# Two-layer hybrid sequence-mixing trunk with adaptive modulation, layer norm and feed-forward

A Trainium2 kernel in raw Bass, and a series of changes to it. Each change is traced through the code, then its result is given.

The kernel runs `DEPTH` = 2 layers over 256 rows of width 2048 that stay in `X`. Each layer has 25 passes of 16 weight units. SP loads a unit into one of eight `RAW` slots, ACT copies it into one of four `WH` slots (`hi_split`), DVE writes the remainder to `WL` (`lo_split`), and PE multiplies into `PB[0..3]` or `PB[4..7]` by the parity of the pass. Nine passes are unrolled in each layer and the other sixteen run in the `GROUPS` loop, while Pool scales `X` and adds the sub-layer outputs to it. Engines are ordered by counting semaphores in `Signal` objects, whose `at(layer, count)` gives the value to wait for; `Order` (`link`) adds an increment and a wait between two instructions of one engine.

## The inputs

The reference program's inputs, by name, type and shape:

~~~text
x: float32 [1, 256, 2048]
c: float32 [1, 2048]
positions: int32 [1, 256]
lb_logits: float32 [2, 512]
w_in: float32 [2, 2048, 6672]
w_out: float32 [2, 2048, 2048]
w_ada: float32 [2, 2048, 12288]
b_ada: float32 [2, 12288]
ln_g: float32 [2, 2, 2048]
ln_b: float32 [2, 2, 2048]
hg_norm_w: float32 [2, 512]
m_conv_w: float32 [2, 4, 1536]
m_conv_b: float32 [2, 1536]
m_dt_bias: float32 [2, 16]
m_a_log: float32 [2, 16]
m_d: float32 [2, 16]
m_norm_w: float32 [2, 1024]
w1: float32 [2, 2048, 8192]
w2: float32 [2, 8192, 2048]
~~~

## The kernel

This version passes the check below. Parts that the changes do not touch are left out, as marked.

~~~python
import math
from contextlib import ExitStack
import numpy as np
import concourse.bass as bass
from concourse import mybir
ALU = mybir.AluOpType
ACT = mybir.ActivationFunctionType
AX = mybir.AxisListType
F32 = mybir.dt.float32
F32R = mybir.dt.float32r
BF16 = mybir.dt.bfloat16
I32 = mybir.dt.int32
ds = bass.ds
P = 128
D = 2048
SEQ = 256
DEPTH = 2
KT = D // P
DFF = 4 * D
IN_COLS = 6672
UW = 1024
RAW_SLOTS, W_SLOTS = 8, 4
NPASS = 25
NUNIT = NPASS * KT
FF0 = 9
GROUPS = 4
ALPHA = (2 * DEPTH) ** 0.25
LN_EPS, RMS_EPS = 1e-5, 1e-6
COL0 = [2048, 3072, 5120, 6144, 0, 1024, 4096]
OUT_ORDER = [4, 5, 6, 7, 0, 1, 2, 3] + list(range(8, 16))
TWO_PI = 2 * math.pi
# ... lines 32 to 34 left out
MAGIC = 1.5 * 2.0 ** 23
K_ID, K_ML, K_TRI, K_DG = 0, 128, 128 + 9 * 128, 128 + 9 * 128 + 384
K_KEEP = K_DG + 1024
K_LM, K_FREQ = K_KEEP, K_KEEP + 1024
K_ALL = K_FREQ + 64
T_C, T_HGW, T_CB, T_MNW, T_CW, T_LB = 192, 208, 216, 240, 256, 352
LINKS = {"act": 5, "dve": 60, "pool": 7}
def constants():
    t = np.arange(P)[:, None]
    r = np.arange(P)[None, :]
    k = np.zeros((P, K_ALL), np.float32)
    k[:, K_ID:K_ID + P] = np.eye(P)
    for lv in range(7):
        s = 64 >> lv
        mid = (r // (2 * s)) * 2 * s + s
        k[:, K_ML + lv * P:K_ML + lv * P + P] = np.where(r >= mid, (t >= mid) & (t <= r), (t > r) & (t < mid))
        same = (t // (2 * s)) == (r // (2 * s))
        k[:, K_LM + lv * P:K_LM + lv * P + P] = same & (t % (2 * s) < s) & (r % (2 * s) >= s)
    k[:, K_ML + 7 * P:K_ML + 8 * P] = t > r
    k[:, K_ML + 8 * P:K_ML + 9 * P] = t <= r
    k[:, K_LM + 7 * P:K_LM + 8 * P] = np.eye(P)
    k[:, K_TRI:K_TRI + P] = t <= r
    k[:, K_TRI + P:K_TRI + 2 * P] = 1.0
    k[:, K_TRI + 2 * P:K_TRI + 3 * P] = t <= r
    i = np.arange(SEQ)[None, :]
    for h in range(4):
        lg = float(np.float32(math.log(1.0 - 2.0 ** (-5 - h))))
        k[:, K_DG + h * SEQ:K_DG + (h + 1) * SEQ] = np.where(i >= t, np.exp(lg * np.maximum(i - t, 0)), 0.0) * P ** -0.5
    expo = np.linspace(0.0, 1.0, 64, dtype=np.float32)
    k[:, K_FREQ:K_FREQ + 64] = np.float32(1.0) / (np.float32(10000.0) ** expo)
    return k
def hybrid_trunk(nc, x, c, positions, lb_logits, w_in, w_out, w_ada, b_ada, ln_g, ln_b, hg_norm_w,
                 m_conv_w, m_conv_b, m_dt_bias, m_a_log, m_d, m_norm_w, w1, w2, consts, out):
    with ExitStack() as ctx:
        place = {"at": (nc.sbuf_base + 63) // 64 * 64}
        def sb(name, shape, dt=F32, at=None):
            size = int(np.prod(shape[1:])) * (2 if dt == BF16 else 4)
            if at is None:
                at = place["at"]
                place["at"] += (size + 31) // 32 * 32
            t = nc.alloc_sbuf_tensor_at(name, shape, dt, offset=at)
            return t
        base = place["at"]
        X = sb("X", [P, 2, D])
# ... lines 79 to 84 left out
        RAW = sb("RAW", [P, RAW_SLOTS, UW])
        WH = sb("WH", [P, W_SLOTS, UW], F32R)
        WL = sb("WL", [P, W_SLOTS, UW], F32R)
        ADR = sb("ADR", [P, 2, UW])
        ACC = sb("ACC", [P, UW])
        K = sb("K", [P, K_KEEP])
        LM = sb("LM", [P, 8 * P], BF16)
        COS = sb("COS", [P, 2, 64])
        SIN = sb("SIN", [P, 2, 64])
        PT = sb("PT", [P, 360])
        ADA = sb("ADA", [P, DEPTH * 96])
        CT = sb("CT", [P, KT])
        LBT = sb("LBT", [P, DEPTH * 4])
        OML = sb("OML", [P, DEPTH * 4])
        MD = sb("MD", [P, DEPTH * 16])
        DTB = sb("DTB", [16, DEPTH])
        NA = sb("NA", [16, DEPTH])
        SC = sb("SC", [P, 2, KT])
        SH = sb("SH", [P, 2, KT])
        GC = sb("GC", [P, KT])
# ... lines 105 to 113 left out
        BN = sb("BN", [P, 2, 4, 6])
        MV = sb("MV", [P, 2, 2])
        NMR = sb("NMR", [P, 2])
        RV = sb("RV", [P, 8])
        RR = sb("RR", [P, 8])
        RA = sb("RA", [P, 8])
        SSQ = sb("SSQ", [P, 8])
        DTR = sb("DTR", [P, 2, 16])
        DTC = sb("DTC", [P, 2, 2, 16])
        CROSSK = sb("CROSSK", [P, P])
        AL1 = sb("AL1", [P, 1])
        IDLE = sb("IDLE", [P, 4])
        SM = sb("SM", [P, P])
        SX = sb("SX", [P, P])
        w_at = place["at"]
        KB = 1024
        def W(name, kb, shape, dt=F32):
            return sb(name, shape, dt, at=w_at + kb * KB)
        XS = W("XS", 0, [P, 2, 1024])
        QT = W("QT", 8, [P, 4, SEQ])
        KTt = W("KTt", 12, [P, 4, SEQ])
        LF = W("LF", 16, [P, 2, 512])
        V = W("V", 20, [P, 2, 512])
        SG = W("SG", 24, [P, 2, 512])
        MS = W("MS", 28, [P, 8, P])
        place["at"] += 32 * KB
        assert place["at"] <= nc.sbuf_usable_end, (place["at"], nc.sbuf_usable_end)
        E = sb("E", [P, 8, P], at=t2h_at)
        EQ = sb("EQ", [P, 8, P], at=t2l_at)
        U = sb("U", [P, 8, SEQ], at=t2h_at + 8 * KB)
        CV = sb("CV", [P, 8, SEQ], at=t2l_at + 8 * KB)
        XD = sb("XD", [P, 2, 1024], at=t2h_at + 8 * KB)
        BU = sb("BU", [P, 4, SEQ], at=t2l_at + 8 * KB)
        BC = W("BC", 8, [P, 4, SEQ])
        CB2 = W("CB2", 12, [P, 4, SEQ])
        SB = W("SB", 12, [P, 2, 384])
        DTW = [sb(f"DTW{i}", [16, SEQ], at=w_at + (28 + i) * KB) for i in range(4)]
        CUM = sb("CUM", [16, SEQ], at=t2l_at + 14 * KB)
        DTT = sb("DTT", [16, SEQ], at=t2l_at + 15 * KB)
        MW = sb("MW", [P, 2, 2, 384], at=t2l_at + 8 * KB)
        QK = W("QK", 20, [P, 2, 1024])
# ... lines 155 to 157 left out
        RSG = W("RSG", 12, [P, 2, 512])
        RQT = sb("RQT", [P, 4, SEQ], at=t2h_at + 8 * KB)
        RKT = sb("RKT", [P, 4, SEQ], at=t2h_at + 12 * KB)
        SR = sb("SR", [P, 4, 384], at=t2l_at + 8 * KB)
        RO = W("RO", 28, [P, 2, 512])
        ZS = W("ZS", 20, [P, 2, 1024])
        JUNK = W("JUNK", 16, [P, 8, P])
        TX = W("TX", 0, [P, 4, SEQ])
        TM = {1: W("TM1", 20, [P, 4, SEQ]), 2: W("TM2", 8, [P, 4, SEQ])}
        TM[3] = TM[2]
        HJ = W("HJ", 0, [P, P])
        GB = W("GB", 8, [P, D])
        LNG = W("LNG", 16, [P, D])
        LNB = W("LNB", 24, [P, D])
        R = W("R", 0, [P, 2, 512])
        SQ = W("SQ", 4, [P, 2, 512])
        ST = W("ST", 0, [P, 3, P])
        LMs = W("LMs", 8, [P, 1024])
        FREQ = W("FREQ", 12, [P, 64])
        POSI = sb("POSI", [P, 2], I32, at=w_at + 13 * KB)
        POSF = W("POSF", 14, [P, 2])
        ANG = W("ANG", 16, [P, 2, 64])
        RND = W("RND", 17, [P, 2, 64])
        S2 = W("S2", 18, [P, 2, 64])
        E16 = W("E16", 19, [P, KT])
        LX = W("LX", 20, [P, 8])
        LMX = W("LMX", 21, [P, 4])
        AL = W("AL", 22, [16, DEPTH])
        PB = [ctx.enter_context(nc.psum_tensor(f"PB{i}", [P, 512], F32)) for i in range(8)]
        class Signal:
            def __init__(self, name, per=0, first=0):
                self.sem = ctx.enter_context(nc.semaphore(name))
                self.per, self.first = per, first
            def at(self, layer, count):
                return self.first + layer * self.per + count
# ... lines 193 to 272 left out
        ff_ready = Signal("ff_ready", 32)
        pro_in = Signal("pro_in")
        pro_x = Signal("pro_x")
        pro_T = Signal("pro_T")
        pro_pt = Signal("pro_pt")
        pro_act = Signal("pro_act")
        pro_dve = Signal("pro_dve")
        out_done = Signal("out_done")
        order = {e: Signal(f"{e}_order", LINKS[e]) for e in LINKS}
        class Order:
            def __init__(self, eng, sig):
                self.eng, self.sig, self.layer, self.n = eng, sig, None, 0
            def start(self, layer):
                if self.layer is None:
                    self.sig.first = self.n
                self.layer, self.n = layer, 0
            def __call__(self, ins):
                ins.then_inc(self.sig.sem, 1)
                self.n += 1
                self.eng.wait_ge(self.sig.sem, self.n if self.layer is None else self.sig.at(self.layer, self.n))
            def end(self, name):
                assert self.n == LINKS[name], (name, self.n)
# ... lines 295 to 306 left out
        HG_O = [(2, 7), (2, 10), (2, 13), (3, 4), (3, 7), (3, 10), (3, 13), (4, 4)]
        M_CUM, M_ARG = [4, 5, 6, 7, 8, 9, 11, 12], [5, 6, 7, 8, 9, 10, 12, 13]
        M_MUL, M_Y = [6, 7, 8, 9, 10, 11, 13, 14], [7, 8, 9, 10, 12, 13, 14, 15]
        def ada_bank(p):
            return 1 if p < 4 else 3
        def width(p):
            return 528 if p == 3 else UW
        def bank(p, b):
            return PB[4 * (p % 2) + b]
        def work(p, b):
            return PB[4 * (1 - p % 2) + b]
        def ada_units(n, span, total):
            half, m = divmod(n, span)
            live = span - 2
            if half >= total or m >= live:
                return []
            return [half * 16 + k for k in range(m * 16 // live, (m + 1) * 16 // live)]
        def ada_due(n, span, total):
            half, m = divmod(n, span)
            return half if half < total and m == span - 2 else None
        def bc(ap, shape):
            return ap.broadcast_to(shape)
        block = ctx.enter_context(nc.Block())
        @block.sync
        def _(sp):
            def ada_load(count, unit, row, col):
                sp.wait_ge(ada_mac.sem, count(unit + 1))
                sp.dma_start(ADR[:, unit % 2, :], w_ada_r[ds(row, P), ds(col, UW)]
                             ).then_inc(ada_in[unit % 2].sem, 16)
            def raw_load(layer, n, slot, src):
                sp.wait_ge(lo_done.sem, lo_done.at(layer, n + 1) - RAW_SLOTS)
                w = src.shape[1]
                sp.dma_start(RAW[:, slot, 0:w], src).then_inc(raw_in[slot].sem, 16)
            for a in range(64):
                ada_load(lambda k: k, a, (a % 16) * P, (a // 16) * UW)
            with sp.Fori(0, DEPTH) as layer:
# ... lines 343 to 353 left out
                with sp.Fori(0, GROUPS) as g:
# ... lines 355 to 366 left out
                    with sp.If(g + 2 * layer < 3):
                        group(True)
                    with sp.Else():
                        group(False)
            sp.wait_ge(x_ready.sem, x_ready.at(DEPTH - 1, 8))
            sp.dma_start(out_r, X[:, :, :]).then_inc(out_done.sem, 16)
            sp.wait_ge(out_done.sem, 16)
        @block.gpsimd
        def _(pool):
            link = Order(pool, order["pool"])
            pool.memset(RV[:, :], 1.0).then_inc(lo_done.sem, RAW_SLOTS)
            pool.memset(RR[:, :], 1.0).then_inc(unit_done.sem, W_SLOTS)
            pool.memset(AL1[:, :], ALPHA)
            pool.memset(IDLE[:, :], 0.0)
            pool.memset(SSQ[:, :], 1.0).then_inc(ada_mac.sem, 2)
            pool.dma_start(X[:, :, :], x_r).then_inc(pro_x.sem, 16)
            pool.wait_ge(pro_x.sem, 16)
            pool.memset(NMR[:, :], 0.0).then_inc(x_ready.sem, 4)
            def scale_x(layer, s):
                for ch in range(4):
                    pool.wait_ge(xT.sem, xT.at(layer, 8 * s + 2 * ch + 2))
                    xc = X[:, :, ch * 512:(ch + 1) * 512]
                    ins = pool.tensor_tensor(xc, xc, bc(AL1[:, :].unsqueeze(1), [P, 2, 512]), ALU.mult)
                link(ins)
            def add_y(layer, k, half):
                for b in range(4):
                    r, col = b // 2, half * UW + (b % 2) * 512
                    pool.wait_ge(gated.sem, gated.at(layer, k + b + 1))
                    xc = X[:, r, col:col + 512]
                    pool.tensor_tensor(xc, xc, R[:, b % 2, :], ALU.add).then_inc(x_add.sem, 1)
            def load_ln(layer, s):
                pool.dma_start(LNG[:, :], ln_g_r[ds(layer * 2 + s, 1), :].squeeze(0).partition_broadcast(P)
                               ).then_inc(ln_gb_in.sem, 16)
                pool.dma_start(LNB[:, :], ln_b_r[ds(layer * 2 + s, 1), :].squeeze(0).partition_broadcast(P)
                               ).then_inc(ln_gb_in.sem, 16)
            def ln_add(layer, s):
                for ch in range(4):
                    pool.wait_ge(ln_mul.sem, ln_mul.at(layer, 4 * s + ch + 1))
                    xc = X[:, :, ch * 512:(ch + 1) * 512]
                    pool.tensor_tensor(xc, xc, bc(LNB[:, ch * 512:(ch + 1) * 512].unsqueeze(1), [P, 2, 512]),
                                       ALU.add).then_inc(x_ready.sem, 1)
            with pool.Fori(0, DEPTH) as layer:
                link.start(layer)
# ... lines 410 to 457 left out
                ro8 = RO[:, :, :].rearrange("p t (h d) -> p (t h) d", d=P)
                pool.tensor_tensor(ro8, ro8, bc(RR[:, 0:8].unsqueeze(2), [P, 8, P]), ALU.mult
                                   ).then_inc(r_rows.sem, 1)
                pool.wait_ge(t2_T.sem, t2_T.at(layer, 3))
                load_ln(layer, 0)
                add_y(layer, 0, 0)
                add_y(layer, 4, 1)
                ln_add(layer, 0)
                pool.wait_ge(x_ready.sem, x_ready.at(layer, 4))
                load_ln(layer, 1)
                scale_x(layer, 1)
                pool.tensor_tensor(IDLE[:, 1:2], IDLE[:, 0:1], IDLE[:, 0:1], ALU.mult)
                with pool.Fori(0, GROUPS) as g:
                    with pool.If(g > 0):
                        add_y(layer, 4 + g * 8, 1)
                    for i in range(8):
                        pool.wait_ge(ff_relu.sem, ff_relu.at(layer, g * 8 + i + 1))
                        if i >= 2:
# ... lines 476 to 483 left out
        def _(act):
# ... lines 485 to 493 left out
            loads += [(ST[:, 0, :], bt[0:128, :]), (ST[0:64, 1, :], bt[128:192, :]),
# ... lines 495 to 499 left out
                      (ST[96:104, 2, :], lb_logits.rearrange("l (t p) -> (l t) p", p=P))]
            for dst, src in loads:
                act.dma_start(dst, src, allow_slow_non_contiguous=True).then_inc(pro_in.sem, 16)
            n_pro = 16 * len(loads)
            act.wait_ge(pro_T.sem, 1)
            act.activation(PT[:, :], PB[0][:, 0:360], ACT.Copy).then_inc(pro_pt.sem, 1)
            act.wait_ge(pro_pt.sem, 1)
            act.activation(E16[:, :], PT[:, T_C:T_C + KT], ACT.Exp, scale=-1.0).then_inc(pro_act.sem, 1)
            act.wait_ge(pro_in.sem, n_pro)
            act.activation(AL[:, :], AL[:, :], ACT.Exp).then_inc(pro_act.sem, 1)
            act.wait_ge(pro_dve.sem, 1)
            act.activation(LX[:, :], LX[:, :], ACT.Exp).then_inc(pro_act.sem, 1)
            act.wait_ge(pro_dve.sem, 2)
            act.activation(SIN[:, :, :], ANG[:, :, :], ACT.Sin).then_inc(pro_act.sem, 1)
            act.activation(S2[:, :, :], ANG[:, :, :], ACT.Sin, scale=0.5).then_inc(pro_act.sem, 1)
            def hi_split(layer, n, m, loads_before, w=UW):
                act.wait_ge(raw_in[m % RAW_SLOTS].sem, raw_in[0].at(layer, (loads_before + 1) * 16))
                act.wait_ge(unit_done.sem, unit_done.at(layer, n + 1) - W_SLOTS)
                act.activation(WH[:, m % W_SLOTS, 0:w], RAW[:, m % RAW_SLOTS, 0:w], ACT.Copy
                               ).then_inc(hi_done.sem, 1)
            def t_out(tt_, src, k, dst, hi_sig, scale, bias):
                for j in range(2):
                    s = scale[:, j:j + 1] if scale is not None else 1.0
                    b = bias[:, j:j + 1] if bias is not None else 0.0
                    cols = src[:, j * SEQ:(j + 1) * SEQ]
                    act.activation(tt_[:, (k + j) % 4, :], cols, ACT.Identity, bias=b, scale=s)
                    act.activation(dst[:, j, :], cols, ACT.Identity, bias=b, scale=s).then_inc(hi_sig.sem, 1)
            def h_chunk(layer, s, ch):
                if ch == 0:
                    act.wait_ge(cols_set.sem, cols_set.at(layer, s + 1))
                for b in (2 * ch, 2 * ch + 1):
                    kt = 2 * b
                    if kt >= 4:
                        act.wait_ge(hT_ready.sem, hT_ready.at(layer, 16 * s + kt - 2))
                    act.wait_ge(xT.sem, xT.at(layer, 8 * s + b + 1))
                    t_out(TX, work(s * FF0, b % 4), kt, HTh[:, kt:kt + 2, :], hT_hi, SC[:, s, kt:kt + 2],
                          SH[:, s, kt:kt + 2])
            def t2_chunk(layer, which, p, banks, kt0, count0, weights=None):
                act.wait_ge(t2_T.sem, t2_T.at(layer, which))
                for i, b in enumerate(banks):
                    kt, k = kt0 + 2 * i, count0 + 2 * i
                    if k >= 6:
                        act.wait_ge(t2_ready.sem, t2_ready.at(layer, k - 2))
                    t_out(TM[which], work(p, b), k, T2h[:, kt:kt + 2, :], t2_hi,
                          None if weights is None else weights[:, 2 * i:2 * i + 2], None)
            def rsqrt(layer, k, cols):
                act.wait_ge(rs_in.sem, rs_in.at(layer, k))
                link(act.activation(RA[:, 0:cols], RV[:, 0:cols], ACT.Ln))
                act.activation(RR[:, 0:cols], RA[:, 0:cols], ACT.Exp, scale=-0.5).then_inc(rs_act.sem, 1)
            def layer_norm_rows(layer, s):
                rsqrt(layer, 4 + s, 2)
                act.wait_ge(rs_out.sem, rs_out.at(layer, 4 + s))
                for ch in range(4):
                    for r in range(2):
                        xc = X[:, r, ch * 512:(ch + 1) * 512]
                        ins = act.activation(xc, xc, ACT.Identity, bias=NMR[:, r:r + 1], scale=RR[:, r:r + 1])
                    ins.then_inc(ln_norm.sem, 1)
            def gate_rows(layer, k, p, parts):
                act.wait_ge(g_bc.sem, g_bc.at(layer, k))
                for i, b in enumerate(parts):
                    ins = act.activation(GB[:, b * 512:(b + 1) * 512], work(p, i)[:, :], ACT.Copy)
                ins.then_inc(g_ready.sem, 1)
            def evacuate(layer, p):
                act.wait_ge(unit_done.sem, unit_done.at(layer, KT * (p + 1)))
                halves = [(r, h) for r in range(2) for h in range(2)]
                if p == 0:
                    act.activation(QT[:, 0:2, :], bank(0, 0)[:, :], ACT.Copy)
                    act.activation(QT[:, 2:4, :], bank(0, 1)[:, :], ACT.Copy)
                    act.activation(EQ[:, 0:4, :], bank(0, 2)[:, :], ACT.Sigmoid)
                    ins = act.activation(EQ[:, 4:8, :], bank(0, 3)[:, :], ACT.Sigmoid)
                elif p in (1, 5):
                    val, gate = (V, SG) if p == 1 else (RVv, RSG)
                    for r in range(2):
                        act.activation(val[:, r, :], bank(p, 2 * r)[:, :], ACT.Copy)
                    for r in range(2):
                        ins = act.activation(gate[:, r, :], bank(p, 2 * r + 1)[:, :], ACT.Silu)
                elif p == 2:
                    for b in range(4):
                        ins = act.activation(U[:, 2 * b:2 * b + 2, :], bank(2, b)[:, :], ACT.Copy)
                elif p == 3:
                    act.activation(BU[:, 0:2, :], bank(3, 0)[:, :], ACT.Copy)
                    act.activation(BU[:, 2:4, :], bank(3, 1)[:, :], ACT.Copy)
                    act.activation(DTR[:, 0, :], bank(3, 2)[:, 0:16], ACT.Copy)
                    ins = act.activation(DTR[:, 1, :], bank(3, 3)[:, 0:16], ACT.Copy)
                elif p == 4:
                    for r, h in halves:
                        ins = act.activation(QK[:, r, h * 512:(h + 1) * 512], bank(4, 2 * r + h)[:, :], ACT.Copy)
                else:
                    for r, h in halves:
                        ins = act.activation(ZS[:, r, h * 512:(h + 1) * 512], bank(6, 2 * r + h)[:, :], ACT.Silu)
                ins.then_inc(set_free.sem, 1)
            def conv_tap3(layer, p, src, dst, first, count):
                act.wait_ge(set_free.sem, set_free.at(layer, p + 1))
                for j in range(count):
                    t = first + j
                    act.activation(dst[:, j, :], src[:, j, :], ACT.Identity, bias=cCB[:, t:t + 1],
                                   scale=cCW[:, 3, t:t + 1]).then_inc(cv_in.sem, 1)
            def hg_out(layer, i, p):
                h, t = divmod(i, 2)
                act.wait_ge(hg_o.sem, hg_o.at(layer, i + 1))
                o = work(p, 2)[:, 0:P]
                act.activation(LF[:, t, h * P:(h + 1) * P], o, ACT.Copy)
                act.activation(HJ[:, :], o, ACT.Square, accum_out=SSQ[:, t * 4 + h:t * 4 + h + 1]
                               ).then_inc(hg_oe.sem, 1)
            with act.Fori(0, DEPTH) as layer:
                link.start(layer)
                h_chunk(layer, 0, 0)
                for p in range(FF0):
                    for kt in range(KT):
                        n = p * KT + kt
                        hi_split(layer, n, n, n // RAW_SLOTS, width(p))
                        at = (p, kt)
                        if p == 0 and kt in (3, 7, 11):
                            h_chunk(layer, 0, (kt + 1) // 4)
                        if kt == 2 and 1 <= p <= 7:
                            evacuate(layer, p - 1)
                        if at == (1, 4):
                            act.wait_ge(hg_f.sem, hg_f.at(layer, 4))
                            act.activation(E[:, :, :], EQ[:, :, :], ACT.Ln).then_inc(hg_lnf.sem, 1)
                        if at == (1, 9):
# ... lines 620 to 669 left out
                            act.activation(RKT[:, 2:4, :], work(6, 3)[:, :], ACT.Copy).then_inc(r_Te.sem, 1)
                        if at == (6, 9):
                            act.wait_ge(r_o.sem, r_o.at(layer, 1))
                            for t in range(2):
                                act.activation(RO[:, t, :], work(6, t)[:, :], ACT.Copy)
                                for h in range(4):
                                    ins = act.activation(JUNK[:, 4 * t + h, :], work(6, t)[:, h * P:(h + 1) * P], ACT.Square,
                                                         accum_out=SSQ[:, t * 4 + h:t * 4 + h + 1])
                            ins.then_inc(r_oe.sem, 1)
                            rsqrt(layer, 2, 8)
                        if at == (6, 14):
                            t2_chunk(layer, 2, 6, (2, 3), 0, 4)
                        if at == (7, 4):
                            act.wait_ge(m_z.sem, m_z.at(layer, 1))
                            for b in range(4):
                                ins = act.activation(ZS[:, b // 2, (b % 2) * 512:(b % 2 + 1) * 512], XS[:, b // 2, (b % 2) * 512:(b % 2 + 1) * 512],
                                                     ACT.Square, accum_out=SSQ[:, b:b + 1])
                            ins.then_inc(m_sq.sem, 1)
                            rsqrt(layer, 3, 4)
                        if at == (7, 9):
                            t2_chunk(layer, 3, 7, (0, 1, 2, 3), 8, 8, cMNW)
                        if at == (7, 13):
                            act.wait_ge(t2_ready.sem, t2_ready.at(layer, 16))
                            gate_rows(layer, 1, 7, range(4))
                layer_norm_rows(layer, 0)
                h_chunk(layer, 1, 0)
                with act.Fori(0, GROUPS) as g:
                    def relu_evac(s):
                        act.wait_ge(unit_done.sem, unit_done.at(layer, KT * (FF0 + g * 4 + s + 1)))
                        k0 = g * 8 + 4 * s
                        if s == 0:
# ... lines 701 to 726 left out
        def _(dve):
# ... lines 728 to 739 left out
            def ada_out(sum_count, col, bank_ap):
                dve.wait_ge(ada_sum.sem, sum_count)
                tt(ADA[:, ds(col, 8)], bank_ap[:, 0:8], PT[:, ds(col, 8)], ALU.add).then_inc(ada_cols.sem, 1)
            n_pro = 16 * 15
            dve.wait_ge(pro_in.sem, n_pro)
            dve.tensor_copy(LM[:, :], LMs[:, :])
            link(dve.tensor_copy(POSF[:, :], POSI[:, :]))
# ... lines 747 to 774 left out
            def lo_split(layer, n, m, w=UW):
                dve.wait_ge(hi_done.sem, hi_done.at(layer, n + 1))
                tt(WL[:, m % W_SLOTS, 0:w], RAW[:, m % RAW_SLOTS, 0:w], WH[:, m % W_SLOTS, 0:w].bitcast(F32),
                   ALU.subtract).then_inc(lo_done.sem, 1)
            def t_lo(tt_, hi_sig, hi_count, k, hi, lo, ready):
                dve.wait_ge(hi_sig.sem, hi_count)
                tt(lo, tt_[:, k % 4, :], hi.bitcast(F32), ALU.subtract).then_inc(ready.sem, 1)
            def h_chunk(layer, s, ch):
                for kt in range(4 * ch, 4 * ch + 4):
                    t_lo(TX, hT_hi, hT_hi.at(layer, 16 * s + kt + 1), kt, HTh[:, kt, :], HTl[:, kt, :], hT_ready)
            def t2_chunk(layer, which, kt0, count0, n):
                for i in range(n):
                    t_lo(TM[which], t2_hi, t2_hi.at(layer, count0 + i + 1), count0 + i, T2h[:, kt0 + i, :],
                         T2l[:, kt0 + i, :], t2_ready)
            def newton(layer, k, cols):
                dve.wait_ge(rs_act.sem, rs_act.at(layer, k))
                link(tt(RA[:, 0:cols], RR[:, 0:cols], RR[:, 0:cols], ALU.mult))
                link(tt(RA[:, 0:cols], RA[:, 0:cols], RV[:, 0:cols], ALU.mult))
                link(ts(RA[:, 0:cols], RA[:, 0:cols], -0.5, 1.5, ALU.mult, ALU.add))
                return tt(RR[:, 0:cols], RR[:, 0:cols], RA[:, 0:cols], ALU.mult)
            def rms(layer, k, cols, width_):
                ts(RV[:, 0:cols], SSQ[:, 0:cols], 1.0 / width_, RMS_EPS, ALU.mult, ALU.add).then_inc(rs_in.sem, 1)
                newton(layer, k, cols).then_inc(rs_out.sem, 1)
            def row_stats(layer, chunks, adds):
                dve.wait_ge(x_add.sem, adds)
                for r in range(2):
                    for ch in chunks:
                        ins = dve.bn_stats(BN[:, r, ch, :], X[:, r, ch * 512:(ch + 1) * 512])
                return ins
            def layer_norm_rows(layer, s, stats):
                link(stats)
                dve.memset(IDLE[:, 2:3], 0.0)
                dve.bn_aggr(MV[:, 0, :], BN[:, 0, :, :].rearrange("p a b -> p (a b)"))
                link(dve.bn_aggr(MV[:, 1, :], BN[:, 1, :, :].rearrange("p a b -> p (a b)")))
                ts(RV[:, 0:2], MV[:, :, 1], LN_EPS, None, ALU.add).then_inc(rs_in.sem, 1)
                link(newton(layer, 4 + s, 2))
                stt(NMR[:, :], MV[:, :, 0], -1.0, RR[:, 0:2], ALU.mult, ALU.mult).then_inc(rs_out.sem, 1)
                dve.wait_ge(ln_gb_in.sem, ln_gb_in.at(layer, 32 * (s + 1)))
                for ch in range(4):
                    dve.wait_ge(ln_norm.sem, ln_norm.at(layer, 4 * s + ch + 1))
                    xc = X[:, :, ch * 512:(ch + 1) * 512]
                    tt(xc, xc, bc(LNG[:, ch * 512:(ch + 1) * 512].unsqueeze(1), [P, 2, 512]), ALU.mult
                       ).then_inc(ln_mul.sem, 1)
            def gate_y(layer, p, k, half, passes, ready):
                dve.wait_ge(unit_done.sem, passes)
                dve.wait_ge(g_ready.sem, g_ready.at(layer, ready))
                for b in range(4):
                    if not (isinstance(k, int) and k + b < 2):
                        dve.wait_ge(x_add.sem, x_add.at(layer, k + b - 1))
                    col = half * UW + (b % 2) * 512
                    tt(R[:, b % 2, :], bank(p, b)[:, :], GB[:, col:col + 512], ALU.mult).then_inc(gated.sem, 1)
            def sub_layer_cols(layer, s):
                a0 = layer * 96 + 48 * s
                ts(SC[:, s, :], ADA[:, ds(a0 + 16, 16)], 1.0, None, ALU.add)
                dve.tensor_copy(SH[:, s, :], ADA[:, ds(a0, 16)]).then_inc(cols_set.sem, 1)
            def gate_cols(layer, k, a0, c0, n):
                ts(GC[:, c0:c0 + n], ADA[:, ds(layer * 96 + a0 + c0, n)], 1.0, None, ALU.add).then_inc(g_cols.sem, 1)
            def conv(layer, src, dst, j, t, last):
                dve.wait_ge(cv_in.sem, cv_in.at(layer, t + 1))
                for tap in (2, 1, 0):
# ... lines 835 to 855 left out
            with dve.Fori(0, DEPTH) as layer:
                link.start(layer)
                dve.wait_ge(ada_cols.sem, ada_cols.at(layer, 0))
                dve.tensor_copy(cHGW[:, :], PT[:, ds(layer * 4 + T_HGW, 4)])
                dve.tensor_copy(cCB[:, :], PT[:, ds(layer * 12 + T_CB, 12)])
# ... lines 861 to 869 left out
                for p in range(FF0):
                    for kt in range(KT):
# ... lines 872 to 884 left out
                        if at == (1, 3):
# ... lines 886 to 890 left out
                            dve.wait_ge(hg_f.sem, hg_f.at(layer, 4))
                            ts(KTt[:, :, :], EQ[:, :, :], -1.0, 1.0, ALU.mult, ALU.add).then_inc(hg_k.sem, 1)
                        if p in (2, 3) and kt in HG_X1:
                            i = (p - 2) * 4 + HG_X1.index(kt)
# ... lines 895 to 909 left out
                        if at == (4, 5):
                            dve.wait_ge(dt_exp.sem, dt_exp.at(layer, 1))
                            ts(DTW[2][:, :], DTW[1][:, :], 1.0, None, ALU.add).then_inc(dt_u.sem, 1)
                        if at == (4, 6):
                            dve.wait_ge(hg_oe.sem, hg_oe.at(layer, 8))
                            rms(layer, 1, 8, P)
                        if at == (4, 7):
# ... lines 917 to 923 left out
                            dve.tensor_tensor_scan(CUM[:, :], bc(ones[0:16, :], [16, SEQ]), DTW[0][:, :], 0.0,
                                                   ALU.mult, ALU.add).then_inc(dt_cum.sem, 1)
                        if at == (4, 11):
                            t2_chunk(layer, 1, 4, 0, 4)
# ... lines 928 to 932 left out
                        if p == 5 and kt in M_MUL:
# ... lines 934 to 937 left out
                            tt(MW[:, i % 2, :, :], MW[:, i % 2, :, :],
                               bc(SB[:, i // 4, :].unsqueeze(1), [P, 2, 384]), ALU.mult).then_inc(m_m.sem, 1)
                        if at in ((5, 11), (5, 15)):
                            gr = 0 if kt == 11 else 1
# ... lines 942 to 989 left out
                        if at == (7, 11):
                            dve.wait_ge(ada_cols.sem, ada_cols.at(layer, 2))
                            gate_cols(layer, 1, 32, 0, 16)
                        if at == (8, 2):
                            gate_y(layer, 7, 0, 0, unit_done.at(layer, KT * (8)), 1)
                        if at == (8, 8):
                            row_stats(layer, (0, 1), x_add.at(layer, 4))
                dve.wait_ge(ada_cols.sem, ada_cols.at(layer, 6))
                sub_layer_cols(layer, 1)
                gate_y(layer, 8, 4, 1, unit_done.at(layer, KT * (9)), 1)
                layer_norm_rows(layer, 0, row_stats(layer, (2, 3), x_add.at(layer, 8)))
                h_chunk(layer, 1, 0)
                with dve.Fori(0, GROUPS) as g:
                    def group(ada):
                        for m in range(4 * KT):
# ... lines 1005 to 1027 left out
                            if m == 34 or m == 63:
                                with dve.If(g < 1):
                                    i = 0 if m == 34 else 1
                                    dve.wait_ge(ada_cols.sem, ada_cols.at(layer, 7 + i))
                                    gate_cols(layer, 2 + i, 80, 8 * i, 8)
                            if m == 50:
# ... lines 1034 to 1042 left out
        def _(pe):
            mm, tr = pe.matmul, pe.transpose
            def ada_sums(mac_count, bank_ap):
                pe.wait_ge(ada_mac.sem, mac_count)
                for i in range(8):
                    ins = mm(bank_ap[:, i:i + 1], ACC[:, i * P:(i + 1) * P], ones, start=True, stop=True)
                ins.then_inc(ada_sum.sem, 1)
            pe.wait_ge(pro_in.sem, 16 * 15)
            for j, rows in enumerate((P, P, 104)):
                ins = tr(PB[0][:, j * P:j * P + rows], ST[0:rows, j, :], ident[0:rows, 0:rows])
            ins.then_inc(pro_T.sem, 1)
            for q in range(4):
                if q:
                    pe.wait_ge(ada_cols.sem, q)
                ada_sums(16 * (q + 1) + 2, PB[4])
            pe.wait_ge(ada_cols.sem, 4)
            def x_transpose(layer, s, ch):
                pe.wait_ge(x_ready.sem, x_ready.at(layer, 4 * s + ch + 1) - 4)
# ... lines 1061 to 1094 left out
            def hg_levels(layer, i, p):
# ... lines 1096 to 1101 left out
                mm(work(p, 1)[:, 0:384], f, K[:, K_ML + 512:K_ML + 896], start=True, stop=True)
                mm(work(p, 1)[:, 384:512], f, K[:, last:last + P], start=True, stop=True).then_inc(hg_x.sem, 1)
            def hg_scores(layer, i, p):
                h, t = divmod(i, 2)
# ... lines 1106 to 1116 left out
            def hg_output(layer, i, p):
# ... lines 1118 to 1124 left out
                ins.then_inc(hg_o.sem, 1)
            def rows_to_t2(src, bank_of, n):
                for j in range(n):
                    for r in range(2):
                        ins = tr(bank_of(j // 2)[:, (j % 2) * SEQ + r * P:(j % 2) * SEQ + (r + 1) * P],
                                 src[:, r, j * P:(j + 1) * P], ident)
                ins.then_inc(t2_T.sem, 1)
            def gate_broadcast(layer, k, p, kts):
                pe.wait_ge(g_cols.sem, g_cols.at(layer, k))
                for i, kt in enumerate(kts):
                    ins = mm(work(p, i // 4)[:, (i % 4) * P:(i % 4 + 1) * P], bc(GC[:, kt:kt + 1], [P, P]), ident,
                             start=True, stop=True)
                ins.then_inc(g_bc.sem, 1)
            with pe.Fori(0, DEPTH) as layer:
                for p in range(FF0):
# ... lines 1140 to 1151 left out
                    if p == 6:
                        pe.wait_ge(m_ye.sem, m_ye.at(layer, 2))
                        pe.wait_ge(ada_cols.sem, ada_cols.at(layer, 4))
                    if p == 7:
                        pe.wait_ge(t2_hi.sem, t2_hi.at(layer, 8))
                    if p == 8:
                        pe.wait_ge(g_ready.sem, g_ready.at(layer, 1))
                    for kt in range(KT):
# ... lines 1160 to 1189 left out
                        if at == (4, 8):
                            pe.wait_ge(cv_act.sem, cv_act.at(layer, 1))
                            pe.wait_ge(hg_oe.sem, hg_oe.at(layer, 8))
                            for r in range(2):
                                for j in range(8):
                                    ins = tr(work(4, 2 * r + j // 4)[:, (j % 4) * P:(j % 4 + 1) * P],
                                             U[:, j, r * P:(r + 1) * P], ident)
                                ins.then_inc(xs_T.sem, 1)
                        if at == (4, 10):
                            pe.wait_ge(xs_rows.sem, xs_rows.at(layer, 1))
                            pe.wait_ge(hg_rows.sem, hg_rows.at(layer, 1))
                            rows_to_t2(LF, lambda b: work(4, b), 4)
                        if at == (4, 11):
                            pe.wait_ge(xs_rows.sem, xs_rows.at(layer, 2))
                            pe.wait_ge(dt_cum.sem, dt_cum.at(layer, 1))
                            for r in range(2):
                                for w, src in enumerate((DTT, CUM)):
                                    c0 = (2 * r + w) * 16
                                    ins = mm(work(4, 2)[:, c0:c0 + 16], src[:, r * P:(r + 1) * P],
                                             ident[0:16, 0:16], start=True, stop=True)
                            ins.then_inc(dt_rows.sem, 1)
                        if at in ((4, 12), (4, 13)):
                            gr = kt - 12
                            if gr == 0:
                                pe.wait_ge(cv_act.sem, cv_act.at(layer, 2))
                            else:
                                pe.wait_ge(t2_hi.sem, t2_hi.at(layer, 4))
                            b_ = work(4, 3 if gr == 0 else 0)
                            mm(b_[:, 0:SEQ], BC[:, gr, 0:P], BC[:, 2 + gr, :], start=True, stop=True)
                            mm(b_[:, SEQ:384], BC[:, gr, P:SEQ], BC[:, 2 + gr, P:SEQ], start=True, stop=True
                               ).then_inc(m_s.sem, 1)
                        if p == 5 and kt in M_CUM:
# ... lines 1222 to 1297 left out
                                pe.wait_ge(m_arg.sem, m_arg.at(layer, 8))
                            if p == 7:
                                pe.wait_ge(set_free.sem, set_free.at(layer, 7))
                            if p == 8:
                                pe.wait_ge(gated.sem, gated.at(layer, 4))
                            ada_sums(ada_mac.at(layer, 16 * (half + 1)), work(p, b_))
                        if 0 < n < FF0 * KT - 1 and ada_due(n - 1, 24, 6) is not None:
                            pe.wait_ge(ada_cols.sem, ada_cols.at(layer, ada_due(n - 1, 24, 6) + 1))
                with pe.Fori(0, GROUPS) as g:
                    for m in range(4 * KT):
                        s, kt = divmod(m, KT)
                        p = FF0 + s
                        if kt == 0:
                            if s == 0:
                                pe.wait_ge(ada_cols.sem, ada_cols.at(layer, 6))
                            if s < 2:
                                pe.wait_ge(gated.sem, gated.at(layer, g * 8 + 4 + 4 * s))
                            else:
                                pe.wait_ge(ff_relu.sem, ff_relu.at(layer, g * 8 + 4 * (s - 1)))
                            if s == 1:
                                pe.wait_ge(hT_hi.sem, hT_hi.at(layer, 32))
# ... lines 1319 to 1332 left out
                        if ada_due(m, 32, 2) is not None:
                            half = ada_due(m, 32, 2)
                            with pe.If(g + 2 * layer < 3):
# ... lines 1336 to 1339 left out
                                ada_sums(ada_mac.at(layer, g * 32 + 96 + 16 * (half + 1)), work(p, 3))
                                pe.wait_ge(ada_cols.sem, ada_cols.at(layer, g * 2 + 7 + half))
                        if m == 63:
                            with pe.If(g < 1):
                                gate_broadcast(layer, 3, p, range(8, 16))
                                pe.wait_ge(g_ready.sem, g_ready.at(layer, 3))
_INS = ["x", "c", "positions", "lb_logits", "w_in", "w_out", "w_ada", "b_ada", "ln_g", "ln_b", "hg_norm_w",
        "m_conv_w", "m_conv_b", "m_dt_bias", "m_a_log", "m_d", "m_norm_w", "w1", "w2"]
def kernel(**inputs):
    import concourse.bacc as _bacc
    from concourse.bass_utils import run_bass_kernel_spmd as _run
    nc = _bacc.Bacc("TRN2", target_bir_lowering=False, num_devices=1)
    nc.disable_value_cache = True
    arrays, args = {}, []
    for name in _INS + ["consts"]:
        a = constants() if name == "consts" else np.ascontiguousarray(inputs[name])
        arrays[f"in_{name}"] = a
        args.append(nc.dram_tensor(f"in_{name}", a.shape, mybir.dt.from_np(a.dtype), kind="ExternalInput").ap())
    args.append(nc.dram_tensor("out_0", (1, SEQ, D), F32, kind="ExternalOutput").ap())
# ... lines 1359 to 1362 left out
~~~

## The check

Each version is built for the chip and then run in the instruction-level simulator with its race detector on. The run must end, and the outputs must be finite and agree with the reference within bounds. A version can fail by a data race (a PSUM bank conflict among them), a semaphore race, a deadlock, NaN or inf, wrong values, a read of memory that it has not written, or a refusal by the build. The simulator fills memory that was never written with NaN and refuses most reads of bytes that still belong to an earlier tile.

## Change 1, to the kernel above

~~~diff
--- before.py
+++ after.py
@@ -505,7 +505,7 @@
             act.activation(PT[:, :], PB[0][:, 0:360], ACT.Copy).then_inc(pro_pt.sem, 1)
             act.wait_ge(pro_pt.sem, 1)
             act.activation(E16[:, :], PT[:, T_C:T_C + KT], ACT.Exp, scale=-1.0).then_inc(pro_act.sem, 1)
-            act.wait_ge(pro_in.sem, n_pro)
+            act.wait_ge(pro_in.sem, 16 * 7)
             act.activation(AL[:, :], AL[:, :], ACT.Exp).then_inc(pro_act.sem, 1)
             act.wait_ge(pro_dve.sem, 1)
             act.activation(LX[:, :], LX[:, :], ACT.Exp).then_inc(pro_act.sem, 1)
@@ -601,16 +601,19 @@
                 act.activation(LF[:, t, h * P:(h + 1) * P], o, ACT.Copy)
                 act.activation(HJ[:, :], o, ACT.Square, accum_out=SSQ[:, t * 4 + h:t * 4 + h + 1]
                                ).then_inc(hg_oe.sem, 1)
+            for n in range(W_SLOTS):
+                hi_split(0, n, n, 0)
             with act.Fori(0, DEPTH) as layer:
                 link.start(layer)
                 h_chunk(layer, 0, 0)
                 for p in range(FF0):
                     for kt in range(KT):
                         n = p * KT + kt
-                        hi_split(layer, n, n, n // RAW_SLOTS, width(p))
+                        if n >= W_SLOTS:
+                            hi_split(layer, n, n, n // RAW_SLOTS, width(p))
                         at = (p, kt)
-                        if p == 0 and kt in (3, 7, 11):
-                            h_chunk(layer, 0, (kt + 1) // 4)
+                        if p == 0 and kt in (5, 9, 13):
+                            h_chunk(layer, 0, kt // 4)
                         if kt == 2 and 1 <= p <= 7:
                             evacuate(layer, p - 1)
                         if at == (1, 4):
@@ -691,6 +694,8 @@
                         if at == (7, 13):
                             act.wait_ge(t2_ready.sem, t2_ready.at(layer, 16))
                             gate_rows(layer, 1, 7, range(4))
+                for n in range(FF0 * KT, FF0 * KT + W_SLOTS):
+                    hi_split(layer, n, n, n // RAW_SLOTS)
                 layer_norm_rows(layer, 0)
                 h_chunk(layer, 1, 0)
                 with act.Fori(0, GROUPS) as g:
~~~

The change lowers ACT's `pro_in` wait from `n_pro` to `16 * 7`, moves the first `W_SLOTS` `hi_split` calls of the layer loop ahead of that loop, adds `W_SLOTS` `hi_split` calls in front of the `GROUPS` loop, and shifts three `h_chunk` calls later. Two things are to be checked: whether a `pro_in` count of 112 proves that the load of `AL` has landed, and whether `hi_split` still handles every unit of both layers exactly once, the `GROUPS` loop included.

On PE, `pe.wait_ge(pro_in.sem, 16 * 15)` stands before the transposes whose last one increments `pro_T`. ACT executes `act.wait_ge(pro_T.sem, 1)` before its own `pro_in` wait, so all fifteen loads have landed by then, `AL` included. A count of 112 alone would not name a load, but nothing rests on it.

`FF0 * KT` is 144. The kernel above splits units 0 to 143 ahead of ACT's `GROUPS` loop, so that loop starts at unit 144. The diff puts units 144 to 147 in front of the loop and leaves the loop as it is, so layer 0 splits unit 144 twice. The added call already raises `hi_done` to the 145 that DVE's `lo_split` of unit 144 asks for. DVE's last other tie to ACT, `h_chunk(layer, 1, 0)`, ends just before ACT's loop.

The second split's `unit_done` wait concerns a unit four earlier, not DVE's read. ACT therefore rewrites `WH[:, 0, :]` unordered with that read, a data race. Layer 1 also never splits units 0 to 3, a fault met only after layer 0's groups.

Verdict: it fails with a data race.

Result: the version failed with a data race.

~~~text
RaceCondition: Single-core race (core 0)
READ(WH_55) without proper synchronization with prior op WRITE(WH_55) which is Activation instruction #372, but this READ is only synchronized with Activation instructions through #371.
Prior Instruction I-11698 : ACT Activation wait:S[unit_done]>=R[Activation_tmp_11695] out=[dt.float32r@WH_55_set:[[4096, 128], [1, 1024]]] in=[dt.float32@RAW_54_set:[[8192, 128], [1, 1024]], 0, 1, 0] func=ActivationFunctionType.Copy  update:S[hi_done]++1
Current Instruction I-17224 : DVE TensorTensor wait:S[hi_done]>=R[DVE_tmp_17221] out=[dt.float32r@WL_56_set:[[4096, 128], [1, 1024]]] in=[dt.float32@RAW_54_set:[[8192, 128], [1, 1024]], dt.float32@WH_55_set:[[4096, 128], [1, 1024]]] op=AluOpType.subtract  update:S[lo_done]++1
~~~

## Change 2, to the kernel above

~~~diff
--- before.py
+++ after.py
@@ -1308,8 +1308,6 @@
                         s, kt = divmod(m, KT)
                         p = FF0 + s
                         if kt == 0:
-                            if s == 0:
-                                pe.wait_ge(ada_cols.sem, ada_cols.at(layer, 6))
                             if s < 2:
                                 pe.wait_ge(gated.sem, gated.at(layer, g * 8 + 4 + 4 * s))
                             else:
@@ -1349,7 +1347,6 @@
     import concourse.bacc as _bacc
     from concourse.bass_utils import run_bass_kernel_spmd as _run
     nc = _bacc.Bacc("TRN2", target_bir_lowering=False, num_devices=1)
-    nc.disable_value_cache = True
     arrays, args = {}, []
     for name in _INS + ["consts"]:
         a = constants() if name == "consts" else np.ascontiguousarray(inputs[name])
~~~

The change removes PE's wait for the sixth `ada_cols` increment at the head of each group and drops the line that disables the value cache. Two things are to be checked: whether the remaining waits order DVE's last `ada_out` read of `PB[7]` before PE's pass 9 writes that bank, and whether cached values derived from `layer` and `g` are current wherever they are used.

`ada_due` yields half 5 at n = 142, so PE's sums go to `work(8, 3)`, which is `PB[7]`; `bank(9, 3)` is the same bank. The wait left at g = 0, s = 0 asks `gated` for 4, all from `gate_y` of pass 7, and does not cover DVE's read. DVE itself, however, waits for `ada_cols.at(layer, 6)` before `layer_norm_rows(layer, 0, ...)`. From there `ln_mul` releases Pool's `ln_add`, whose `x_ready` increment is what PE awaits in the first line of `x_transpose` at s = 1. Pass 9 multiplies the `HTh` tiles that ACT makes from those transposes in `h_chunk(layer, 1, 0)`, so PE is past that wait before it writes `PB[7]`.

`layer` and `g` come from each engine's own `Fori`. Every printed count that depends on them is an expression such as `self.first + layer * self.per + count`, used inside the loop that owns the index; after the layer loop SP uses the constant `DEPTH - 1`. A cached value goes stale when it is built straight from a register that the kernel rewrites, and no printed line handles a register.

Verdict: it passes the check.

Result: the version passed the check.

## Change 3, to the kernel above

~~~diff
--- before.py
+++ after.py
@@ -803,7 +803,6 @@
                 return ins
             def layer_norm_rows(layer, s, stats):
                 link(stats)
-                dve.memset(IDLE[:, 2:3], 0.0)
                 dve.bn_aggr(MV[:, 0, :], BN[:, 0, :, :].rearrange("p a b -> p (a b)"))
                 link(dve.bn_aggr(MV[:, 1, :], BN[:, 1, :, :].rearrange("p a b -> p (a b)")))
                 ts(RV[:, 0:2], MV[:, :, 1], LN_EPS, None, ALU.add).then_inc(rs_in.sem, 1)
@@ -1205,8 +1204,7 @@
                             for r in range(2):
                                 for w, src in enumerate((DTT, CUM)):
                                     c0 = (2 * r + w) * 16
-                                    ins = mm(work(4, 2)[:, c0:c0 + 16], src[:, r * P:(r + 1) * P],
-                                             ident[0:16, 0:16], start=True, stop=True)
+                                    ins = tr(work(4, 2)[:, c0:c0 + 16], src[:, r * P:(r + 1) * P], ident[0:16, 0:16])
                             ins.then_inc(dt_rows.sem, 1)
                         if at in ((4, 12), (4, 13)):
                             gr = kt - 12
~~~

The change removes the `IDLE` memset from DVE's `layer_norm_rows` and replaces the identity matmuls that turn `DTT` and `CUM` into rows with `tr` calls. Two things are to be checked: whether `link(stats)` alone orders every `bn_stats` write of `BN` before `bn_aggr` reads it, and whether the four `tr` calls build and leave the same values in `work(4, 2)`.

For s = 0, `row_stats` issues `bn_stats` for chunks 0 and 1 at `(8, 8)` and for chunks 2 and 3 after pass 8, over two rows, so eight instructions fill `BN`. It returns the last one, and `link(stats)` puts an increment on that instruction and waits for it. VectorE's queue is strict FIFO, so this completion stands behind the seven earlier ones, and a semaphore is enough for a same-engine read after write. The memset wrote `IDLE[:, 2:3]`, which no printed line reads, and carried no increment; the wait now holds `bn_aggr` itself.

`mm` computed `src.T @ ident[0:16, 0:16]` from 16 partitions by 128 columns, a `[128, 16]` transpose. `tr` takes the same operands to the same shape, and the prologue already builds this form with `ST[0:rows, j, :]` and `ident[0:rows, 0:rows]` for 104 rows. `DTT`, `CUM` and the bank are fp32, so the values are unchanged. The outputs start at columns 0, 16, 32 and 48: they are disjoint, nothing accumulates, and clearing written-bits leaves data in place. The last `ins` still increments `dt_rows`.

Verdict: it passes the check.

Result: the version passed the check.

## Change 4, to the kernel above

~~~diff
--- before.py
+++ after.py
@@ -386,7 +386,7 @@
                 for ch in range(4):
                     pool.wait_ge(xT.sem, xT.at(layer, 8 * s + 2 * ch + 2))
                     xc = X[:, :, ch * 512:(ch + 1) * 512]
-                    ins = pool.tensor_tensor(xc, xc, bc(AL1[:, :].unsqueeze(1), [P, 2, 512]), ALU.mult)
+                    ins = pool.tensor_scalar(xc, xc, ALPHA, 0.0, ALU.mult, ALU.add)
                 link(ins)
             def add_y(layer, k, half):
                 for b in range(4):
@@ -466,7 +466,6 @@
                 pool.wait_ge(x_ready.sem, x_ready.at(layer, 4))
                 load_ln(layer, 1)
                 scale_x(layer, 1)
-                pool.tensor_tensor(IDLE[:, 1:2], IDLE[:, 0:1], IDLE[:, 0:1], ALU.mult)
                 with pool.Fori(0, GROUPS) as g:
                     with pool.If(g > 0):
                         add_y(layer, 4 + g * 8, 1)
~~~

The change makes `scale_x` multiply `X` with an immediate `tensor_scalar` in place of `AL1`, and removes the Pool instruction on `IDLE` before the `GROUPS` loop. Two things are to be checked: whether `tensor_scalar` after each `xT` wait builds and leaves `X` scaled by `ALPHA`, and whether the wait in `link(ins)` builds and holds as the last instruction before `pool.Fori(0, GROUPS)`.

`AL1` held `ALPHA` in every partition, so the old product was X times `ALPHA`; the new instruction computes X times `ALPHA` plus 0.0, with both scalars as immediates. Operand and output are the same SBUF slice `xc`, taken in the same order, so each element is replaced by its own result. The wait `xT.at(layer, 8 * s + 2 * ch + 2)` still stands in front, so PE has transposed both banks of a chunk before Pool overwrites it. There are still four instructions and one `link(ins)` per call, which leaves the seven links of `pool` intact.

`link` puts the increment on the fourth chunk and waits for it. By the Trainium skill's "GPSIMD Engine Reference", an instruction completes when all eight cores have finished, and a core starts the next one only after its share of the previous, so this count covers all four chunks. The wait is its own line on the queue: PE likewise ends its `GROUPS` body with `pe.wait_ge(g_ready.sem, g_ready.at(layer, 3))`. The removed instruction touched only `IDLE` columns 0 and 1 and carried no increment. Pool enters the loop with `X` scaled.

Verdict: it passes the check.

Result: the version passed the check.
